# A change to a kernel

A Trainium2 kernel in raw Bass. Each change is traced through the code before it is run; then its result is given, and at the end why.

## The inputs

From the reference program:

~~~python
D_MODEL = 1024
BATCH = 1
SEQ = 512
DEPTH = 2
N_MIXERS = 2
EXPAND = 2
D_INNER = EXPAND * D_MODEL
EPS = 1e-6
GLA_HEADS = 4
GLA_KEY_DIM = D_MODEL // 2
GLA_DK = GLA_KEY_DIM // GLA_HEADS
GLA_DV = D_INNER // GLA_HEADS
GLA_GATE_RANK = 16
GLA_GATE_TAU = 16.0
GLA_CHUNK = 64
GLA_IN = 2 * GLA_KEY_DIM + 2 * D_INNER + GLA_GATE_RANK
S5_GROUP = 16
S5_GROUPS = D_INNER // S5_GROUP
S5_STATE = 64
S5_DT_MIN = 1e-3
S5_DT_MAX = 1e-1
S5_IN = 2 * D_INNER
N_GLA = (DEPTH + 1) // 2
N_S5 = DEPTH // 2
DEPTH_2 = 1
N_META = 16
ROPE_THETA = 10000.0
BLOCK_Q = 128
MLA_HEADS = 8
MLA_Q_RANK = 256
MLA_KV_RANK = 128
MLA_NOPE_DIM = 64
MLA_ROPE_DIM = 32
MLA_QK_DIM = MLA_NOPE_DIM + MLA_ROPE_DIM
MLA_V_DIM = 64
DSA_HEADS = 8
DSA_HEAD_DIM = 64
IDX_HEADS = 8
IDX_DIM = 64
TOPK_MAX = 256
MIX_WIDTH = MLA_HEADS * MLA_V_DIM + DSA_HEADS * DSA_HEAD_DIM
C_IN = sum(IN_SIZES)
D_FF_RAW = -(-8 * D_MODEL // 3)
D_FF = -(-D_FF_RAW // 256) * 256
_drawn_inputs = setup_inputs
def setup_inputs(seed=0):
    out = dict(first_inputs(seed))
    for name, value in second_inputs(seed + 1).items():
        if name != "x":
            out[name + "_2"] = value
    return out
def setup_inputs(seed=0):
    import zlib
    import numpy as np
    out = dict(_drawn_inputs(seed))
    spreads = {}
    factors = {'gla_norm': 3.199,
     'gla_head_gain': 5.782,
     's5_norm': 8.0,
     's5_lam_re': 8.0,
     's5_log_dt': 2.708,
     's5_b_re': 3.427,
     's5_b_im': 3.424,
     's5_c_re': 3.442,
     's5_c_im': 3.415,
     's5_b_glu': 8.0,
     'final_norm': 3.691,
     'attn_norm_g_2': 3.568,
     'mla_q_norm_g_2': 8.0,
     'mla_kv_norm_g_2': 8.0,
     'ffn_norm_g_2': 3.735,
     'final_norm_g_2': 2.783}
    for name, (base, spread) in spreads.items():
        noise = np.random.default_rng([zlib.crc32(name.encode()), seed]).standard_normal(out[name].shape)
        drawn = base * np.exp(spread * noise) if base else spread * noise
        out[name] = __import__('jax').numpy.asarray(drawn.astype(out[name].dtype))
    for name, factor in factors.items():
        out[name] = (out[name] * factor).astype(out[name].dtype)
    return out
~~~

## The kernel

This version passes the check below. Parts that the changes do not touch are left out, as marked.

~~~python
import math
from contextlib import ExitStack
import numpy as np
import concourse.bass as bass
from concourse import mybir
F32 = mybir.dt.float32
I32 = mybir.dt.int32
U32 = mybir.dt.uint32
F32R = mybir.dt.float32r
ALU = mybir.AluOpType
ACT = mybir.ActivationFunctionType
AX_X = mybir.AxisListType.X
P = 128
T = 512
D = 1024
KD = D // P
EPS = 1e-6
GH, GDK, GDV, GCH, GRANK, GTAU = 4, 128, 512, 64, 16, 16.0
DI = 2 * D
KI = DI // P
G_Q, G_K, G_V, G_Z, G_R = 0, 512, 1024, 3072, 5120
NPAIR = T // P
# ... lines 23 to 55 left out
NSLOT = 3
C_ID, C_ONE, C_SM, C_NM, C_NI, C_SG, C_NSG, C_EPS, C_HPI, C_N = 0, 128, 256, 768, 833, 898, 899, 900, 901, 902
C_GM, C_RST = 0, 512
R_C, R_S, R_MC, R_MS, R_P, R_MP, C_CB, R_N = 0, 528, 1056, 1584, 2112, 2240, 2368, 2896
PV_GLA, PV_BG, PV_HG, PV_S5, PV_BGLU, PV_DS, PV_FIN, PV_ATT, PV_GQ, PV_GKV, PV_FFN, PV_FIN2, PV_N = \
# ... lines 61 to 99 left out
        self.t, self.loads, self.slot = t, loads, t % 2
class Plan:
    def __init__(self):
        self.loads, self.tiles, self.last_use, self.value = [], {}, [], []
        self.n, self.count = 0, [0] * NSLOT
        self.size = []
    def load(self, *parts):
        n = len(self.loads)
        self.size.append(max(at + int(np.prod(shape)) for _, at, shape, *_ in parts))
        self.loads.append(parts)
        self.count[n % NSLOT] += 16 * len(parts)
        self.value.append(self.count[n % NSLOT])
        self.last_use.append(None)
        return n
    def tile(self, stage, *loads):
        t = Tile(self.n, loads)
        self.n += 1
        self.tiles.setdefault(stage, []).append(t)
        for n in loads:
            self.last_use[n] = t.t
        return t
def build(nc, a, out):
    w1 = a["gla_w_in"][0].rearrange("(k p) m -> p k m", p=P)
# ... lines 123 to 133 left out
    plan = Plan()
    def pairs(stage, w, c0, n):
        for m in range(0, n, 2):
            ld = plan.load((w[:, :, c0 + m * P:c0 + (m + 2) * P], 0, (KD, 2 * P)))
            plan.tile(stage, ld)
            plan.tile(stage, ld)
    def singles(stage, w, n):
        for m in range(n):
            plan.tile(stage, plan.load((w[:, :, m * P:(m + 1) * P], 0, (KI, P))))
    def token_major(stage, w, c0, n, tiles):
        for m in range(n):
            lds = [plan.load((w[:, 4 * j:4 * j + 4, c0 + m * T:c0 + (m + 1) * T], 0, (4, T))) for j in range(2)]
            for _ in range(tiles):
# ... lines 147 to 153 stand in the diff
    s5_load = {}
    def s5_tile(stage, m):
        if (stage, m // 2) not in s5_load:
            c0 = (DI if stage == "s5_z" else 0) + (m // 2) * 2 * P
            w = wg2[:, 0:GA] if stage == "glu_a" else w2
            s5_load[stage, m // 2] = plan.load((w[:, :, c0:c0 + 2 * P], 0, (KD, 2 * P)))
        plan.tile(stage, s5_load[stage, m // 2])
# ... lines 161 to 166 left out
    for stage, m in S5_LAST:
# ... lines 168 to 171 left out
    s5_used = [sum(plan.last_use[n] < tiles_[0].t for n in range(S5_END)) for tiles_ in
               [[plan.tiles[tile[0]][tile[1]] for tile in BESIDE[b] if tile] for b in range(NBATCH)]]
    LOWS = [range(s5_used[b - 1] + 3 if b else S5_LOAD + 3, s5_used[b] + 3) for b in range(NBATCH)]
    VALUE_LOADS = [plan.tiles["gla_v"][2 * m].loads[1] for m in range(1, 4)]
# ... lines 176 to 183 left out
    plan.tile("kk", ld)
    plan.tile("ckv", ld)
# ... lines 186 to 192 left out
    for _ in range(2):
        plan.tile("uqr", ld)
    for _ in range(MH // 2):
        plan.tile("uqn", ld)
    wkv = wukv.rearrange("p (h m) -> p h m", h=MH)
    ld = plan.load((wkv[:, :, 0:MNOPE], 0, (MH, MNOPE)), (wkv[:, :, MNOPE:P], MH * MNOPE, (MH, MV)))
    for _ in range(MH // 2):
        plan.tile("ukn", ld)
    for _ in range(3):
        plan.tile("ukvv", ld)
    pairs("attn_out", wo3, 0, KD)
    for m in range(KF):
        ld = plan.load((wga[:, :, m * P:(m + 1) * P], 0, (KD, P)), (wup[:, :, m * P:(m + 1) * P], KD * P, (KD, P)))
        plan.tile("ffn_up", ld)
    for m in range(KD):
        plan.tile("ffn_down", *[plan.load((wdn[:, 11 * j:11 * j + 11, m * P:(m + 1) * P], 0, (11, P))) for j in range(2)])
    tiles = plan.tiles
    HALVES = [t.loads[0] for stage in ("gla_v", "vs", "ffn_down") for t in tiles[stage] if plan.last_use[t.loads[0]] == t.t]
# ... lines 211 to 230 left out
    with ExitStack() as ctx:
# ... lines 232 to 236 left out
        def place(name, shape, at=None, dt=F32):
            size = int(np.prod(shape[1:])) * 4
            off = (top[0] if at is None else at) + 31 & -32
            t = nc.alloc_sbuf_tensor_at(name, list(shape), dt, offset=off)
            if at is None:
                top[0] = off + size
            ends.append(off + size)
            return t, off + size
# ... lines 245 to 248 left out
        ring_lo, _ = place("ring_lo", [P, NSLOT, SLOT], ring_off, F32R)
# ... lines 250 to 252 left out
        pv = keep("pv", [P, PV_N])
# ... lines 254 to 257 left out
        hrs = keep("hrs", [P, GH * NPAIR])
# ... lines 259 to 265 left out
        XT = keep("XT", [P, KD, T])
        lo = top[0] + 31 & -32
        K1 = 1024
        HTh, _ = place("HTh", [P, KD, T], lo, F32R)
        HTl, _ = place("HTl", [P, KD, T], lo + 16 * K1, F32R)
        QG, _ = place("QG", [P, GH, T], lo + 32 * K1)
        KG, _ = place("KG", [P, GH, T], lo + 40 * K1)
        LA, _ = place("LA", [P, GH, T], lo + 48 * K1)
        ATT = LA
        KE, _ = place("KE", [P, NPAIR, GH * GDK], lo + 56 * K1)
        V, _ = place("V", [P, NPAIR, DI], lo + 64 * K1)
        xtok, _ = place("xtok", [P, NPAIR, D], lo + 64 * K1)
        o = lo + 96 * K1
        WG, o = place("WG", [P, T], o)
        R16, o = place("R16", [P, T], o)
# ... lines 281 to 286 stand in the diff
        O, _ = place("O", [P, NPAIR, KI, P], lo + 64 * K1)
        Ol, _ = place("Ol", [P, NPAIR, KI, P], lo + 64 * K1, F32R)
        Oh, _ = place("Oh", [P, KI, T], lo + 96 * K1, F32R)
        SZ, _ = place("SZ", [P, 2, T], lo + 32 * K1)
        hsum, _ = place("hsum", [P, GH, T], lo + 40 * K1)
        gmask, o = place("gmask", [P, T], lo + 128 * K1)
        dec, _ = place("dec", [P, GH, NCH], o)
# ... lines 294 to 299 left out
        TPg, o = place("TPg", [P, 8, P], o)
        assert o <= lo + 128 * K1
        r8f8, _ = place("r8f8", [P, 2, P], pvr_off)
# ... lines 303 to 329 left out
        rs5, _ = place("rs5", [P, T], lo + 124 * K1)
        M_tmp, _ = place("M_tmp", [P, BG, NB1], lo + 128 * K1)
        YB, YIN = sq[:, 0, 0:T], sq[:, 1, 0:T]
        SZ5 = [rs1[:, 0:T], ssq[:, 0:T]]
        Z, _ = place("Z", [P, KI, T], lo + 16 * K1)
        Zl = [place("Zl0", [P, KI // 2, T], lo + 64 * K1, F32R)[0], place("Zl1", [P, KI // 2, T], lo, F32R)[0]]
        Ul, _ = place("Ul", [P, KI, T], lo + 64 * K1, F32R)
        Uh, _ = place("Uh", [P, KI - GA, T], lo + 96 * K1, F32R)
        UAh, _ = place("UAh", [P, GA, T], lo, F32R)
        UAl, _ = place("UAl", [P, GA, T], lo + 48 * K1, F32R)
        ygate, _ = place("ygate", [P, T], lo + 128 * K1)
# ... lines 341 to 355 left out
        OAh, _ = place("OAh", [P, KD, T], u2_lo, F32R)
# ... lines 357 to 368 left out
        CK, _ = place("CK", [P, T2], att_lo)
# ... lines 370 to 378 left out
        QR, _ = place("QR", [P, 2, T], oa_lo)
# ... lines 380 to 386 left out
        OAl, _ = place("OAl", [P, KD, T], oa_lo, F32R)
        PT2, o = place("PT2", [P, 2, TPAD], o)
        U3h, _ = place("U3h", [P, KD, T], lo, F32R)
        U3l, o = place("U3l", [P, KD, T], att_lo, F32R)
        HF, _ = place("HF", [P, KF, T], o)
# ... lines 392 to 396 left out
        FO, _ = place("FO", [P, KD, T], lo)
        OT, _ = place("OT", [P, NPAIR, D], att_lo)
        PS = ctx.enter_context(nc.psum_tensor("PS", [P, 4, 512], F32))
        PA = ctx.enter_context(nc.psum_tensor("PA", [P, 4, 512], F32))
        def sem(name):
            return ctx.enter_context(nc.semaphore(name))
        landed = [sem(f"landed{i}") for i in range(NSLOT)]
        tile_done = sem("tile_done")
        slot_free = [sem("slot_free0"), sem("slot_free1")]
        con_in, pv_in, wg_in, out_done = sem("con_in"), sem("pv_in"), sem("wg_in"), sem("out_done")
        ident_in, x_in = sem("ident_in"), [sem(f"x_in{i}") for i in range(NPAIR)]
        pv_ps, pv_sb, r16_ready = sem("pv_ps"), sem("pv_sb"), sem("r16_ready")
        rs_ps = sem("rs_ps")
        squares_summed, half_used = sem("squares_summed"), sem("half_used")
        whi_ready, wlo_ready = sem("whi_ready"), sem("wlo_ready")
        val_ready, xhi_ready, xlo_ready = sem("val_ready"), sem("xhi_ready"), sem("xlo_ready")
        xT_ps, xT_even, xT_odd = sem("xT_ps"), sem("xT_even"), sem("xT_odd")
        sq_ready, sq_used, std_ready, rstd_ready, normed = (
            sem("sq_ready"), sem("sq_used"), sem("std_ready"), sem("rstd_ready"), sem("normed"))
        act_chain, dve_chain, pool_chain = sem("act_chain"), sem("dve_chain"), sem("pool_chain")
        wg_zero, gate_ps, gate_ev, gl_ready, la_ready, ex_ready, de_ready, kx_ready, qkg_ready, ke_ready = (
            sem("wg_zero"), sem("gate_ps"), sem("gate_ev"), sem("gl_ready"), sem("la_ready"), sem("ex_ready"),
            sem("de_ready"), sem("kx_ready"), sem("qkg_ready"), sem("ke_ready"))
        hsq_ready, hsq_used, hsum_ps, hstd_ready, hrstd_ready, hrows_ps, zg_ready, zsil_ready = (
            sem("hsq_ready"), sem("hsq_used"), sem("hsum_ps"), sem("hstd_ready"), sem("hrstd_ready"), sem("hrows_ps"),
            sem("zg_ready"), sem("zsil_ready"))
        keT_ps, keT_sb, att_ps, att_sb, kv_ps, S_ready, o_ps = (
            sem("keT_ps"), sem("keT_sb"), sem("att_ps"), sem("att_sb"), sem("kv_ps"), sem("S_ready"), sem("o_ps"))
        par_in, gx_ready, tp_ready, pt_ps, pt_sb, pw_ready, sin_ready = (
            sem("par_in"), sem("gx_ready"), sem("tp_ready"), sem("pt_ps"), sem("pt_sb"), sem("pw_ready"), sem("sin_ready"))
        u_out = [sem(f"u_out{i}") for i in range(4)]
        ub_in, y_out, y_in = [sem("ub_in_even"), sem("ub_in_odd")], sem("y_out"), sem("y_in")
# ... lines 429 to 435 stand in the diff
            sem("km_ready"), sem("v_ps"), sem("m_ready"), sem("y_ps"), sem("y_sb"))
        frac_ready, rot_ready, dk_ready, rot_used, yd_ready, gelu_done = (
            sem("frac_ready"), sem("rot_ready"), sem("dk_ready"), sem("rot_used"), sem("yd_ready"), sem("gelu_done"))
        def x_bank(k):
            return PS[:, k, :] if k < 4 else PA[:, k - 4, :]
        ident = con[:, C_ID:C_ID + P]
        ones = con[:, C_ONE:C_ONE + P]
        def read_out(eng, tile):
            eng.wait_ge(slot_free[tile.slot], tile.t // 2 + 1)
        mt_in, mt_ps, mt_sb, rt_in, pad_zero = sem("mt_in"), sem("mt_ps"), sem("mt_sb"), sem("rt_in"), sem("pad_zero")
        ro_ps, ro_read, roped, kr_copied, pb_zero = sem("ro_ps"), sem("ro_read"), sem("roped"), sem("kr_copied"), sem("pb_zero")
        wi_ps, wi_ready, idx_ps, relu_ready, acc_used = (
            sem("wi_ps"), sem("wi_ready"), sem("idx_ps"), sem("relu_ready"), sem("acc_used"))
        score_ps, reduced, exp_ready, rsum_ready, p_ready = (
            sem("score_ps"), sem("reduced"), sem("exp_ready"), sem("rsum_ready"), sem("p_ready"))
        pT_ps, pT_sb, pv_out_ps, oa_ready = sem("pT_ps"), sem("pT_sb"), sem("pv_out_ps"), sem("oa_ready")
        silu_ready, fo_ready, ot_ps, ot_copied, ot_first, ot_second = (
            sem("silu_ready"), sem("fo_ready"), sem("ot_ps"), sem("ot_copied"), sem("ot_first"), sem("ot_second"))
        g12_ready, sq2_ready, squares2_summed, var_ready, rows_used = (
            sem("g12_ready"), sem("sq2_ready"), sem("squares2_summed"), sem("var_ready"), sem("rows_used"))
        mg_ready, mh_ready, ml_ready, ki_copied, gate_ready, h_ready = (
            sem("mg_ready"), sem("mh_ready"), sem("ml_ready"), sem("ki_copied"), sem("gate_ready"), sem("h_ready"))
# ... lines 458 to 495 left out
        def slot_view(n, shape, at=0, of=None):
            size = int(np.prod(shape))
            v = (ring if of is None else of)[:, n % NSLOT, at:at + size]
            return v.rearrange("p (k m) -> p k m", k=shape[0]) if len(shape) == 2 else v
        def parts_view(n, shape, at=0):
            return slot_view(n, shape, at, ring_hi), slot_view(n, shape, at, ring_lo)
        def both(pair, *index):
            return tuple(x[index] for x in pair)
# ... lines 504 to 546 left out
        def pe_program(pe):
            def weights_in(n):
                low_parts(pe, n)
            def open_tile(tile):
                weights_in(tile.loads[0])
                if tile.t >= 2:
                    pe.wait_ge(slot_free[tile.slot], tile.t // 2)
# ... lines 554 to 557 left out
            def feature_tile(tile, weights, rhs, nk, width=T, rows=P, split=None, beside=None):
                open_tile(tile)
                for k in range(nk):
                    if split:
                        pe.wait_ge(xlo_ready, SPLITS[split][0] + k + 1)
                    w, x = weights(k), rhs(k)
                    if width == T:
                        m = product(PS[0:rows, 2 * tile.slot, 0:T], w, x, k == 0, k == nk - 1)
                    else:
                        for h in range(2):
                            m = product(PS[0:rows, 2 * tile.slot + h, 0:HALF], w, tuple(y[:, h * HALF:(h + 1) * HALF] for y in x),
                                        k == 0, k == nk - 1)
                    if k == nk - 1:
                        m.then_inc(tile_done, 1)
                    if beside:
                        beside(k)
            def pair_stage(stage, rhs, width=T, split=None, then=None, beside=None, between=None):
                first = tiles[stage][:2] if split else []
                for tile in first:
                    open_tile(tile)
                for k in range(KD if split else 0):
                    pe.wait_ge(xlo_ready, SPLITS[split][0] + k + 1)
                    for i, tile in enumerate(first):
                        w = parts_view(tile.loads[0], (KD, 2 * P))
                        m = product(PS[:, 2 * tile.slot, 0:T], both(w, slice(None), k, slice(i * P, (i + 1) * P)), rhs(k),
                                    k == 0, k == KD - 1)
                        if k == KD - 1:
                            m.then_inc(tile_done, 1)
                    if between:
                        between(k)
                for i, tile in enumerate(tiles[stage]):
                    if i >= len(first):
                        w = parts_view(tile.loads[0], (KD, 2 * P))
                        feature_tile(tile, lambda k: both(w, slice(None), k, slice((i % 2) * P, (i % 2 + 1) * P)), rhs, KD, width,
                                     beside=beside and (lambda k: beside(i, k)))
                    if then and (i > 0 or not first):
                        for done_i in (0, 1) if first and i == 1 else (i,):
                            then(done_i)
# ... lines 596 to 602 left out
            def token_stage(stage, x, ntiles, then=None):
                for i, tile in enumerate(tiles[stage]):
                    first = 2 * (i % ((ntiles + 1) // 2))
                    count = min(2, ntiles - first)
                    for j in range(2):
                        open_tile(tile) if j == 0 else weights_in(tile.loads[1])
                        w = parts_view(tile.loads[j], (4, T))
                        for b in range(count):
                            for k in range(4):
                                m = product(PS[:, 2 * tile.slot + b, :], x(4 * j + k, first + b), both(w, slice(None), k),
                                            j == 0 and k == 0, j == 1 and k == 3)
                        if j == 0:
                            half_done(tile, m)
                        else:
                            m.then_inc(tile_done, 1)
                        if then:
                            then(i, j)
# ... lines 620 to 637 left out
            for tt in range(NPAIR):
                pe.wait_ge(x_in[tt], 16)
                for k in range(KD):
                    m = pe.transpose(x_bank(k)[:, tt * P:(tt + 1) * P], xtok[:, tt, k * P:(k + 1) * P], ident)
# ... lines 642 to 647 left out
            HTp = (HTh, HTl)
            first = tiles["gla_q"][:2]
            wh, wl = parts_view(first[0].loads[0], (KD, 2 * P))
            pe.wait_ge(whi_ready, 1)
            pe.wait_ge(xT_even, 2)
            for k in range(KD):
                pe.wait_ge(xlo_ready, SPLITS["gla"][0] + k + 1)
                for i, tile in enumerate(first):
                    for x in HTp:
# ... lines 657 to 659 left out
            for i, tile in enumerate(first):
                for k in range(KD):
                    m = pe.matmul(PS[:, 2 * tile.slot, 0:T], wl[:, k, i * P:(i + 1) * P], HTh[:, k, :], start=False, stop=k == KD - 1)
                m.then_inc(tile_done, 1)
            for i, tile in enumerate(tiles["gla_q"][2:]):
                w = parts_view(tile.loads[0], (KD, 2 * P))
# ... lines 666 to 698 stand in the diff
                        n = KV_COUNT[c, h]
                        if n > 2:
                            pe.wait_ge(S_ready, n - 2)
                        r = slice((c % 2) * GCH, (c % 2) * GCH + GCH)
                        pe.matmul(PA[:, (n - 1) % 2, :], KE[r, tt, h * P:(h + 1) * P], V[r, tt, h * GDV:(h + 1) * GDV],
# ... lines 704 to 706 left out
            for tt in range(NPAIR):
                for h in range(GH):
                    if h + 1 < GH:
# ... lines 710 to 715 stand in the diff
                    for e in range(4):
                        dst = PA[:, 2 + no % 2, e * P:(e + 1) * P]
                        es = slice(h * GDV + e * P, h * GDV + (e + 1) * P)
                        m = pe.matmul(dst, V[:, tt, es], ATT[:, h, tt * P:(tt + 1) * P], start=True, stop=False)
                        for c in range(max(2 * tt, 1), 2 * tt + 2):
                            r = slice((c % 2) * GCH, (c % 2) * GCH + GCH)
                            m = pe.matmul(dst[:, r], S[:, (c - 1) % 3, es], QG[:, h, c * GCH:(c + 1) * GCH],
# ... lines 723 to 725 left out
            def head_sums():
                pe.wait_ge(hsq_used, GH * NPAIR)
                for h in range(GH):
# ... lines 729 to 732 left out
            def head_rows():
                pe.wait_ge(hrstd_ready, 1)
                for h in range(GH):
                    for tt in range(NPAIR):
# ... lines 737 to 743 stand in the diff
            def dense(stage, m, k0, k1):
                tile = tiles[stage][m]
                if k0 == 0:
                    open_tile(tile)
                w = parts_view(tile.loads[0], (KD, 2 * P))
                for k in range(k0, k1):
# ... lines 750 to 753 left out
                    x = fresh(k) if stage == "glu_a" else both((HT5h, HT5l), slice(None), k)
                    ins = product(PS[:, 2 * tile.slot, 0:T], both(w, slice(None), k, slice((m % 2) * P, (m % 2 + 1) * P)),
                                  x, k == 0, k == KD - 1)
                if k1 == KD:
                    ins.then_inc(tile_done, 1)
            def c_to_columns(b):
# ... lines 760 to 762 left out
                pe.transpose(PS[:, 3, 0:P], CN[:, b % 2, 0:P], ident)
                pe.transpose(PS[:, 3, P:2 * P], CN[:, b % 2, SP_:SP_ + P], ident).then_inc(c_ps, 1)
# ... lines 765 to 1074 left out
        def act_program(act):
# ... lines 1076 to 1111 left out
            def split_weights(upto):
                while done[0] <= min(upto, len(plan.loads) - 1):
                    n = done[0]
                    done[0] += 1
                    act.wait_ge(landed[n % NSLOT], plan.value[n])
                    act.activation(ring_hi[:, n % NSLOT, 0:plan.size[n]], ring[:, n % NSLOT, 0:plan.size[n]], ACT.Copy)\
                        .then_inc(whi_ready, 1)
            def high(name, i, src, dst):
                if name in VALS:
                    act.wait_ge(val_ready, VALS[name] + i + 1)
                act.activation(dst, src, ACT.Copy).then_inc(xhi_ready, 1)
# ... lines 1123 to 1125 left out
            def evac(tile, dst, func=ACT.Copy, rows=P, **kw):
                split_weights(tile.loads[-1] + 1)
                act.wait_ge(tile_done, tile.t + 1)
# ... lines 1129 to 1147 left out
            act.activation(pv[:], PA[:, 3, 3 * P:3 * P + PV_N], ACT.Copy).then_inc(pv_sb, 1)
            act.wait_ge(pv_sb, 1)
            def input_tile(k):
                act.wait_ge(xT_ps, k + 1)
                act.activation(XT[:, k, :], x_bank(k), ACT.Copy).then_inc(xT_odd, 1)
            def input_high(k):
                act.wait_ge(*((xT_odd, (k + 1) // 2) if k % 2 else (xT_even, k // 2 + 1)))
                act.activation(HTh[:, k, :], XT[:, k, :], ACT.Copy, scale=pv[:, PV_GLA + k:PV_GLA + k + 1]).then_inc(xhi_ready, 1)
            split_weights(0)
            act.dma_start(con[:, C_SM:C_N], a["shape_constants"][:, C_SM:C_N]).then_inc(con_in, 16)
            act.dma_start(gmask[:], a["chunk_constants"][:, C_GM:C_GM + T]).then_inc(con_in, 16)
# ... lines 1159 to 1182 left out
            for i, tile in enumerate(tiles["gla_k"]):
                evac(tile, KG[:, i, :])
            split_weights(tiles["gla_r"][0].loads[-1] + 1)
            def value(i):
                tile = tiles["gla_v"][i]
                split_weights(tile.loads[-1] + 1)
                act.wait_ge(tile_done, tile.t + 1)
                for b in range(2):
                    tt = (i % 2) * 2 + b
                    m = act.activation(V[:, tt, (i // 2) * T:(i // 2 + 1) * T], PS[:, 2 * tile.slot + b, :], ACT.Copy, scale=rsc[:, tt:tt + 1])
# ... lines 1193 to 1195 left out
            split_weights(tiles["gla_v"][0].loads[1])
            act.wait_ge(rstd_ready, NORMS["gla"][1] + 1)
            for h in range(GH):
                act.wait_ge(gate_ps, h + 1)
                link(act.activation(LA[:, h, :], PA[:, h, :], ACT.Identity, bias=pv[:, PV_BG + h:PV_BG + h + 1]))
                act.nop().then_inc(gate_ev, 1)
# ... lines 1202 to 1207 left out
                if h > 0:
                    act.wait_ge(qkg_ready, h)
                act.activation(ex_p[:], LA[:, h, :], ACT.Exp, scale=1.0 / GTAU).then_inc(ex_ready, 1)
                act.activation(ex_n[:], LA[:, h, :], ACT.Exp, scale=-1.0 / GTAU).then_inc(ex_ready, 1)
                act.wait_ge(de_ready, h + 1)
                act.activation(kend[:, h, :], kend[:, h, :], ACT.Exp, scale=1.0 / GTAU).then_inc(kx_ready, 1)
# ... lines 1214 to 1227 stand in the diff
                for h in range(GH):
                    act.wait_ge(o_ps, n + 1)
                    act.activation(O[:, tt, 4 * h:4 * h + 4, :], PA[:, 2 + n % 2, :].rearrange("p (e c) -> p e c", e=4), ACT.Copy)
# ... lines 1231 to 1234 left out
            split_weights(tiles["gla_z"][0].loads[-1] + 1)
            act.wait_ge(hsum_ps, 1)
            act.activation(hrs[:], PA[:, 0, 0:GH * NPAIR], ACT.Sqrt, scale=1.0 / GDV, bias=con[:, C_EPS:C_EPS + 1]).then_inc(hstd_ready, 1)
            def output_high(i):
                act.wait_ge(val_ready, VALS["o"] + i + 1)
                act.activation(by_pair(Oh[:, i, :]), O[:, :, i, :], ACT.Copy).then_inc(xhi_ready, 1)
            for i, tile in enumerate(tiles["gla_z"]):
# ... lines 1242 to 1247 left out
            act.wait_ge(pt_ps, 1)
            for i in range(2):
                act.activation(PT[:, 4 * i:4 * i + 4, :].rearrange("p a b -> p (a b)"), PS[:, 1 + 2 * i, :], ACT.Copy).then_inc(pt_sb, 1)
# ... lines 1251 to 1254 left out
            for i, tile in enumerate(tiles["gla_out"]):
# ... lines 1256 to 1259 left out
                act.wait_ge(tile_done, tile.t + 1)
# ... lines 1261 to 1269 left out
            def z_tile(m):
                read_out(act, tiles["s5_z"][m])
                act.activation(SZ5[m % 2], SZ5[m % 2], ACT.Silu).then_inc(zs_ready, 1)
                act.wait_ge(zs_ready, m + 1)
                act.dma_start(z_dram[m * P:(m + 1) * P, :], SZ5[m % 2]).then_inc(z_out[m % 2], 16)
            def part_tile(m):
                tile = tiles["glu_a"][m]
                n = KI + m
                act.wait_ge(tile_done, tile.t + 1)
                act.wait_ge(z_out[n % 2], 16 * (n // 2))
                act.activation(SZ5[n % 2], PS[:, 2 * tile.slot, :], ACT.Copy).then_inc(slot_free[tile.slot], 1)
# ... lines 1281 to 1286 left out
            def columns(b):
# ... lines 1288 to 1290 left out
                act.activation(CZ[:, b % 2, :], PS[:, 3, 0:2 * P], ACT.Copy).then_inc(cz_sb, 1)
# ... lines 1292 to 1301 left out
            def b_rows(b, h):
# ... lines 1303 to 1305 left out
                act.activation(WB[:, 4 * h:4 * h + 4, :], PS[:, 1, :].rearrange("p (g m) -> p g m", g=4), ACT.Copy).then_inc(wb_sb, 1)
# ... lines 1307 to 1316 left out
            def outputs_of(b):
# ... lines 1318 to 1320 left out
                act.activation(YB, PA[:, 0, :], ACT.Copy).then_inc(y_sb, 1)
# ... lines 1322 to 1550 left out
            for i, tile in enumerate(tiles["ffn_down"]):
# ... lines 1552 to 1555 left out
                if i == 5:
                    act.wait_ge(ot_ps, 4)
                    for tt in range(NPAIR):
                        act.activation(OT[:, tt, 0:T], PA[:, tt, :], ACT.Copy).then_inc(ot_copied, 1)
                act.wait_ge(tile_done, tile.t + 1)
# ... lines 1561 to 1567 left out
            for tt in range(NPAIR):
                act.activation(OT[:, tt, 0:T], OT[:, tt, 0:T], ACT.Copy, scale=rsc[:, tt:tt + 1]).then_inc(ot_first, 1)
        def dve_program(dve):
# ... lines 1571 to 1613 left out
            dve.memset(WG[:], 0.0).then_inc(wg_zero, 1)
            def low_weights(n):
                at = slice(0, plan.size[n])
                dve.wait_ge(whi_ready, n + 1)
                tt(ring_lo[:, n % NSLOT, at], ring[:, n % NSLOT, at], ring_hi[:, n % NSLOT, at].bitcast(F32), ALU.subtract).then_inc(wlo_dve, 1)
            def input_tile(k):
                dve.wait_ge(xT_ps, k + 1)
                dve.tensor_copy(XT[:, k, :], x_bank(k)).then_inc(xT_even, 1)
            def input_low(k):
                dve.wait_ge(xhi_ready, SPLITS["gla"][0] + k + 1)
                stt(out=HTl[:, k, :], in0=XT[:, k, :], scalar=pv[:, PV_GLA + k:PV_GLA + k + 1], in1=HTh[:, k, :].bitcast(F32),
# ... lines 1625 to 1639 left out
                sum_squares("gla", i)
            scales("gla", T)
            link(dve.tensor_copy(rs1[:], scale_rows(T)))
            for stage, dst in (("gla_q", QG), ("gla_k", KG)):
# ... lines 1644 to 1649 stand in the diff
            read_out(dve, tile)
            dve.nop().then_inc(r16_ready, 1)
            dve.wait_ge(con_in, 48)
            for h in range(GH):
# ... lines 1654 to 1661 left out
                dve.tensor_tensor(kend[:, h, :].rearrange("p (c t) -> p c t", t=GCH), last.broadcast_to([P, NCH, GCH]), la3,
# ... lines 1663 to 1665 left out
                link(dve.scalar_tensor_tensor(out=QG[:, h, :], in0=QG[:, h, :], scalar=GDK ** -0.5, in1=ex_p[:],
                                              op0=ALU.mult, op1=ALU.mult))
                dve.wait_ge(kx_ready, h + 1)
                dve.tensor_tensor(kend[:, h, :], kend[:, h, :], KG[:, h, :], ALU.mult).then_inc(ke_ready, 1)
                dve.wait_ge(ke_ready, h + 1)
                dve.tensor_tensor(KG[:, h, :], KG[:, h, :], ex_n[:], ALU.mult).then_inc(qkg_ready, 1)
                if h == 1:
                    low_weights(VALUE_LOADS[0])
            dve.wait_ge(qkg_ready, GH)
# ... lines 1675 to 1705 left out
            dve.wait_ge(gx_ready, 1)
            expm1(g[0], g[1], g[2], g[3], g[4], gi[:])
            mul(g[3], g[3], g[4])
# ... lines 1709 to 1714 stand in the diff
            link(ts(g[10], g[9], -1.0, 1.0, ALU.mult, ALU.add))
            tp = [TPg[:, i, 0:SP_] for i in range(8)]
            mul(tp[0], g[4], g[10])
            mul(tp[1], g[4], g[8])
# ... lines 1719 to 1736 left out
            mul(g[13], g[13], g[13])
            mul(tp[6], g[13], g[13])
            link(ts(g[13], g[7], float(TB), None, ALU.mult))
# ... lines 1740 to 1751 stand in the diff
                here = sq[:, n % 2, :]
                link(tt(here[:, 0:2 * P], here[:, 0:2 * P], here[:, 2 * P:4 * P], ALU.add))
                tt(hsum[:, h, tp * P:(tp + 1) * P], here[:, 0:P], here[:, P:2 * P], ALU.add).then_inc(hsq_used, 1)
            summed_heads = 0
            for n, (c, h) in enumerate(KV_ORDER):
                step = GH * (c // 2) + h
# ... lines 1758 to 1761 left out
                if c >= 3:
                    dve.wait_ge(o_ps, GH * ((c - 2) // 2) + h + 1)
# ... lines 1764 to 1771 left out
            for n in range(summed_heads, GH * NPAIR):
# ... lines 1773 to 1775 left out
            def gate(i):
                tile = tiles["gla_z"][i]
                dve.wait_ge(tile_done, tile.t + 1)
# ... lines 1779 to 1821 left out
            for i, tile in enumerate(tiles["gla_out"]):
# ... lines 1823 to 1831 left out
                dve.wait_ge(tile_done, tile.t + 1)
                dve.tensor_tensor(XT[:, i, :], XT[:, i, :], PS[:, 2 * tile.slot, :], ALU.add).then_inc(slot_free[tile.slot], 1)
# ... lines 1834 to 2122 left out
            for n, rounds in zip(range(FIRST_QS, len(ROTATIONS)), (5, 5, 4, 4, 4, 4, 3, 2, 1, 0, 0)):
                rotate(n)
                select(rounds)
                if n == FIRST_QR - 1:
                    dve.wait_ge(roped, FIRST_QR)
                    dve.wait_ge(tile_done, tiles["vs"][-1].t + 1)
                    dve.tensor_copy(Km[MNOPE:MQK, :, :], KR[MNOPE:MQK, :].unsqueeze(1).broadcast_to([MROPE, MH, T2])).then_inc(kr_copied, 1)
            for tile in tiles["ukvv"]:
                i = tile.t - tiles["ukvv"][0].t
                nb = 2 if i < 2 else 1
                dve.wait_ge(tile_done, tile.t + 1)
# ... lines 2134 to 2174 left out
            for i, tile in enumerate(tiles["attn_out"]):
                dve.wait_ge(tile_done, tile.t + 1)
                tt(XT[:, i, :], XT[:, i, :], PS[:, 2 * tile.slot, :], ALU.add).then_inc(slot_free[tile.slot], 1)
# ... lines 2178 to 2185 left out
            for i, tile in enumerate(tiles["ffn_up"]):
                dve.wait_ge(tile_done, tile.t + 1)
# ... lines 2188 to 2192 left out
                read_out(dve, tile)
                tt(HF[:, i, :], HF[:, i, :], SF[:, i % 2, :], ALU.mult).then_inc(h_ready, 1)
            low("h", KF - 1, HF[:, KF - 1, :], hfh(KF - 1), HFl[:, KF - 1, :])
            for i, tile in enumerate(tiles["ffn_down"]):
                sum_squares("fin2", i - 1)
                dve.wait_ge(tile_done, tile.t + 1)
                tt(XT[:, i, :], XT[:, i, :], PS[:, 2 * tile.slot, :], ALU.add).then_inc(slot_free[tile.slot], 1)
                read_out(dve, tile)
                ts(FO[:, i, :], XT[:, i, :], pv[:, PV_FIN2 + i:PV_FIN2 + i + 1], None, ALU.mult).then_inc(fo_ready, 1)
# ... lines 2202 to 2205 left out
            for j in range(NPAIR):
                ts(OT[:, j, T:D], PA[:, j, :], rsc[:, j:j + 1], None, ALU.mult).then_inc(ot_second, 1)
        def pool_program(pool):
            pool.dma_start(glr[:], a["s5_lam_re"][0]).then_inc(par_in, 16)
# ... lines 2210 to 2216 stand in the diff
                    n = done[0]
                    done[0] += 1
                    if n in DVE_LOADS:
                        continue
                    at = slice(0, plan.size[n])
                    pool.wait_ge(whi_ready, n + 1)
                    pool.tensor_tensor(ring_lo[:, n % NSLOT, at], ring[:, n % NSLOT, at], ring_hi[:, n % NSLOT, at].bitcast(F32),
                                       ALU.subtract).then_inc(wlo_ready, 1)
                    low_parts(pool, n)
            split_weights(S5_LOAD)
            pool.wait_ge(pw_ready, 1)
            pool.wait_ge(tile_done, tiles["gla_out"][-1].t + 1)
            def factor(i, b):
                return PW[:, i, :, b * BG:(b + 1) * BG].rearrange("p k g -> p g k").unsqueeze(3).broadcast_to([P, BG, TB, SGRP])
            def rows(ap):
                return ap.rearrange("p (g j) -> p g j", g=BG).unsqueeze(2).broadcast_to([P, BG, TB, SGRP])
# ... lines 2233 to 2270 left out
        def sp_program(sp):
            def factor_loads(b):
                gs = slice(b * BG, (b + 1) * BG)
                if b == 0:
                    sp.wait_ge(tile_done, tiles["gla_z"][-1].t + 1)
# ... lines 2276 to 2307 left out
            for n, parts in enumerate(plan.loads):
                if n >= NSLOT:
                    if n - NSLOT in HALVES:
                        sp.wait_ge(half_used, HALVES.index(n - NSLOT) + 1)
                    else:
                        sp.wait_ge(tile_done, plan.last_use[n - NSLOT] + 1)
                for src, at, shape, *cols in parts:
                    dst = slot_view(n, shape, at)
                    sp.dma_start(dst[:, :, cols[0]] if cols else dst, src).then_inc(landed[n % NSLOT], 16)
# ... lines 2317 to 2319 left out
                if n == S5_LOAD + 2:
                    for tile in tiles["gla_out"][-2:]:
                        read_out(sp, tile)
                    sp.dma_start(xt_dram.rearrange("(k p) n -> p k n", p=P), XT[:]).then_inc(xt_out, 16)
# ... lines 2324 to 2380 left out
~~~

## The check

Each version is built for the chip and then run in the instruction-level simulator with its race detector on. The run must end, and the outputs must be finite and agree with the reference within bounds. A version can fail by a data race, a semaphore race, a deadlock, NaN or inf, wrong values, a read of memory that it has not written, or a refusal by the build. The simulator fills memory that was never written with NaN and refuses most reads of bytes that still belong to an earlier tile.

## Change 1, to the kernel above

~~~diff
--- before.py
+++ after.py
@@ -147,7 +147,7 @@
                 plan.tile(stage, *lds)
     pairs("gla_q", w1, G_Q, 4)
     pairs("gla_k", w1, G_K, 4)
-    plan.tile("gla_r", plan.load((w1[:, :, G_R + GRANK - P:G_R + GRANK], 0, (KD, P))))
+    plan.tile("gla_r", plan.load((w1[:, :, G_R - GRANK:G_R + GRANK], 0, (KD, 2 * GRANK))))
     token_major("gla_v", w1, G_V, 4, 2)
     pairs("gla_z", w1, G_Z, KI)
     singles("gla_out", wo1, KD)
@@ -281,6 +281,7 @@
         la_e, o = place("la_e", [P, T], o)
         ex_p, o = place("ex_p", [P, T], o)
         ex_n, o = place("ex_n", [P, T], o)
+        wr, _ = place("wr", [P, KD, 2 * GRANK], o - 2 * K1)
         kend, o = place("kend", [P, GH, T], o)
         rst, o = place("rst", [P, T], o)
         S, _ = place("S", [P, 3, GH * GDV], lo + 96 * K1)
@@ -429,7 +430,7 @@
         z_out, z_in, xt_out, xt_in = [sem("z_out0"), sem("z_out1")], [sem(f"z_in{i}") for i in range(4)], sem("xt_out"), sem("xt_in")
         km_zero, gz_ready, wlo_dve, w_dve = sem("km_zero"), sem("gz_ready"), sem("wlo_dve"), sem("w_dve")
         part_in, sig_ready = [sem("part_in0"), sem("part_in1")], sem("sig_ready")
-        rs5_used, zs_ready = sem("rs5_used"), sem("zs_ready")
+        rs5_used, zs_ready, wr_ready = sem("rs5_used"), sem("zs_ready"), sem("wr_ready")
         small_in = [sem("small_in0"), sem("small_in1")]
         c_ps, cz_sb, bf_ready, b_ps, wb_sb, w_ready, k_ps, km_ready, v_ps, m_ready, y_ps, y_sb = (
             sem("c_ps"), sem("cz_sb"), sem("bf_ready"), sem("b_ps"), sem("wb_sb"), sem("w_ready"), sem("k_ps"),
@@ -666,33 +667,41 @@
                 feature_tile(tile, lambda k: both(w, slice(None), k, slice(i * P, (i + 1) * P)), lambda k: both(HTp, slice(None), k), KD)
             norm_sums("gla", T)
             pair_stage("gla_k", lambda k: both(HTp, slice(None), k), then=lambda i: norm_rows("gla", T) if i == 0 else None)
-            w = parts_view(tiles["gla_r"][0].loads[0], (KD, P))
-            feature_tile(tiles["gla_r"][0], lambda k: both(w, slice(None), k), lambda k: both(HTp, slice(None), k), KD)
-            pe.wait_ge(wg_in, 16)
-            pe.wait_ge(r16_ready, 1)
-            for h in range(GH):
-                pe.matmul(PA[:, h, :], WG[:, h * P:(h + 1) * P], R16[:], start=True, stop=True).then_inc(gate_ps, 1)
-            token_stage("gla_v", lambda k, b: both(HTp, slice(None), k, slice(b * P, (b + 1) * P)), NPAIR)
-            for h in range(GH):
-                pe.wait_ge(gate_ev, h + 1)
-                pe.wait_ge(ke_ready, h + 1)
-                for tt in range(NPAIR):
-                    m = pe.transpose(PA[:, h, tt * P:(tt + 1) * P], kend[:, h, tt * P:(tt + 1) * P], ident)
-                m.then_inc(keT_ps, 1)
-            for h in range(GH):
-                pe.wait_ge(qkg_ready, h + 1)
-                pe.wait_ge(keT_sb, h + 1)
-                for tt in range(NPAIR):
-                    s = slice(tt * P, (tt + 1) * P)
-                    m = pe.matmul(PA[:, h, s], KG[:, h, s], QG[:, h, s], start=True, stop=True)
-                m.then_inc(att_ps, 1)
-            read_out(pe, tiles["gla_v"][-1])
-            read_out(pe, tiles["gla_v"][-2])
+            tile = tiles["gla_r"][0]
+            open_tile(tile)
+            pe.wait_ge(wr_ready, 1)
+            for k in range(0, KD, 4):
+                for q in range(4):
+                    m = pe.matmul(PS[32 * q:32 * q + 32, 2 * tile.slot, 0:T], wr[:, k + q, :], XT[:, k + q, :], start=k == 0, stop=k == 4)
+            m.then_inc(tile_done, 1)
+            def gates():
+                pe.wait_ge(wg_in, 16 * 4)
+                pe.wait_ge(r16_ready, 1)
+                for h in range(GH):
+                    pe.matmul(PA[:, h, :], WG[:, h * P:(h + 1) * P], R16[:], start=True, stop=True).then_inc(gate_ps, 1)
+            def turned_keys():
+                for h in range(GH):
+                    pe.wait_ge(gate_ev, h + 1)
+                    pe.wait_ge(ke_ready, h + 1)
+                    for tt in range(NPAIR):
+                        m = pe.transpose(PA[:, h, tt * P:(tt + 1) * P], kend[:, h, tt * P:(tt + 1) * P], ident)
+                    m.then_inc(keT_ps, 1)
+            def inner_products():
+                for h in range(GH):
+                    pe.wait_ge(qkg_ready, h + 1)
+                    pe.wait_ge(keT_sb, h + 1)
+                    for tt in range(NPAIR):
+                        s = slice(tt * P, (tt + 1) * P)
+                        m = pe.matmul(PA[:, h, s], KG[:, h, s], QG[:, h, s], start=True, stop=True)
+                    m.then_inc(att_ps, 1)
+            token_stage("gla_v", lambda k, b: both(HTp, slice(None), k, slice(b * P, (b + 1) * P)), NPAIR,
+                        then=lambda i, j: {(0, 0): gates, (5, 0): turned_keys, (6, 0): inner_products}.get((i, j), lambda: None)())
             pe.wait_ge(att_sb, GH)
-            pe.wait_ge(tp_ready, 1)
-            for i in range(8):
-                m = pe.transpose(PS[:, 1 + 2 * (i // 4), (i % 4) * P:(i % 4 + 1) * P], TPg[:, i, :], ident)
-            m.then_inc(pt_ps, 1)
+            def turned_parameters():
+                pe.wait_ge(tp_ready, 1)
+                for i in range(8):
+                    m = pe.transpose(PS[:, 1 + 2 * (i // 4), (i % 4) * P:(i % 4 + 1) * P], TPg[:, i, :], ident)
+                m.then_inc(pt_ps, 1)
             def additions_of(tt, h):
                 for c in (2 * tt, 2 * tt + 1):
                     if c < NCH - 1:
@@ -710,6 +719,9 @@
                         additions_of(tt, h + 1)
                     elif tt + 1 < NPAIR:
                         additions_of(tt + 1, 0)
+                    if tt == 0 and h == 1:
+                        read_out(pe, tiles["gla_v"][-2])
+                        read_out(pe, tiles["gla_v"][-1])
                     if no >= 2:
                         pe.wait_ge(hsq_ready, no - 1)
                     pe.wait_ge(S_ready, KV_COUNT[2 * tt, h])
@@ -737,7 +749,7 @@
                         n = h * NPAIR + tt
                         m = pe.matmul(PA[:, h, tt * P:(tt + 1) * P], hrs[:, n:n + 1].broadcast_to([P, P]), ident, start=True, stop=True)
                 m.then_inc(hrows_ps, 1)
-            pair_stage("gla_z", lambda k: both(HTp, slice(None), k), then=lambda i: head_rows() if i == 0 else None,
+            pair_stage("gla_z", lambda k: both(HTp, slice(None), k), then=lambda i: {0: head_rows, 2: turned_parameters}.get(i, lambda: None)(),
                        beside=lambda i, k: head_sums() if i == 0 and k == 4 else None)
             single_stage("gla_out", lambda k: (Oh[:, k, :], Ol[:, :, k, :]), split="o")
             pe.wait_ge(pt_sb, 2)
@@ -1214,14 +1226,15 @@
                 value(h)
             for i in range(4, 8):
                 value(i)
+                if i == 4:
+                    for h in range(GH):
+                        act.wait_ge(keT_ps, h + 1)
+                        act.activation(KE[:, :, h * P:(h + 1) * P], PA[:, h, :].rearrange("p (t d) -> p t d", t=NPAIR), ACT.Copy)\
+                            .then_inc(keT_sb, 1)
                 if i == 5:
                     act.wait_ge(gx_ready, 1)
                     act.activation(gt[:, 8, :], gt[:, 7, :], ACT.Sin, scale=TWO_PI).then_inc(sin_ready, 1)
                     act.activation(gt[:, 9, :], gt[:, 7, :], ACT.Sin, scale=TWO_PI / 2).then_inc(sin_ready, 1)
-            for h in range(GH):
-                act.wait_ge(keT_ps, h + 1)
-                act.activation(KE[:, :, h * P:(h + 1) * P], PA[:, h, :].rearrange("p (t d) -> p t d", t=NPAIR), ACT.Copy)\
-                    .then_inc(keT_sb, 1)
             link(act.activation(warm[:], con[:, C_EPS:C_EPS + 1], ACT.Sqrt))
             n = 0
             for tt in range(NPAIR):
@@ -1644,6 +1657,11 @@
                 for i, tile in enumerate(tiles[stage]):
                     read_out(dve, tile)
                     link(tt(dst[:, i, :], dst[:, i, :], rs1[:], ALU.mult))
+                    if stage == "gla_k" and i == 1:
+                        n = tiles["gla_r"][0].loads[0]
+                        dve.wait_ge(landed[n % NSLOT], plan.value[n])
+                        tt(wr[:], slot_view(n, (KD, 2 * GRANK)), pv[:, PV_GLA:PV_GLA + KD].unsqueeze(2).broadcast_to([P, KD, 2 * GRANK]),
+                           ALU.mult).then_inc(wr_ready, 1)
             tile = tiles["gla_r"][0]
             dve.wait_ge(tile_done, tile.t + 1)
             tt(R16[:], PS[:, 2 * tile.slot, 0:T], rs1[:], ALU.mult).then_inc(slot_free[tile.slot], 1)
@@ -1709,6 +1727,9 @@
             link(stt(out=g[5], in0=g[4], scalar=-1.0, in1=g[3], op0=ALU.add, op1=ALU.add))
             link(tt(g[4], g[3], g[4], ALU.add))
             low_weights(VALUE_LOADS[2])
+            for h in range(GH):
+                dve.wait_ge(att_ps, h + 1)
+                dve.copy_predicated(ATT[:, h, :], gmask[:].bitcast(U32), PA[:, h, :]).then_inc(att_sb, 1)
             dve.wait_ge(sin_ready, 2)
             mul(g[9], g[9], g[9])
             link(ts(g[9], g[9], 2.0, None, ALU.mult))
@@ -1740,12 +1761,7 @@
             round_to(g[14], g[13])
             link(tt(tp[7], g[13], g[14], ALU.subtract))
             dve.tensor_copy(TPg[:, :, SP_:P], TPg[:, :, 0:SP_]).then_inc(tp_ready, 1)
-            for h in range(GH):
-                dve.wait_ge(att_ps, h + 1)
-                dve.copy_predicated(ATT[:, h, :], gmask[:].bitcast(U32), PA[:, h, :]).then_inc(att_sb, 1)
             dve.wait_ge(keT_ps, GH)
-            for tile in tiles["gla_v"][-2:]:
-                read_out(dve, tile)
             def head_squares(n):
                 tp, h = n // GH, n % GH
                 dve.wait_ge(hsq_ready, n + 1)
@@ -2210,7 +2226,8 @@
             pool.dma_start(gli[:], a["s5_lam_im"][0]).then_inc(par_in, 16)
             pool.dma_start(gdt[:, 0:1], a["s5_log_dt"][0].rearrange("(g o) -> g o", o=1)).then_inc(par_in, 16)
             pool.wait_ge(wg_zero, 1)
-            pool.dma_start(WG[P - GRANK:P, :], a["gla_w_gate_up"][0]).then_inc(wg_in, 16)
+            for q in range(4):
+                pool.dma_start(WG[2 * GRANK * q + GRANK:2 * GRANK * (q + 1), :], a["gla_w_gate_up"][0]).then_inc(wg_in, 16)
             done = [0]
             def split_weights(upto):
                 while done[0] <= min(upto, len(plan.loads) - 1):
~~~

### Trace

1. The hunks, in order.
 - Plan: the gla_r load narrows from 128 columns to 32 (5104..5135), shape (8, 32).
 - Placement: `wr`, [128, 8, 32] F32, sits at `o - 2 * K1`, inside ex_n.
 - Semaphores: `wr_ready` is added.
 - PE: gla_r becomes eight fp32 matmuls on four 32-partition strips of one PS bank. Gates, key transposes and inner products become callbacks of the gla_v stage. The gla_v read-outs move into the output loop.
 - PE: the TPg transposes (PS banks 1 and 3) move to gla_z, after tile 2.
 - ACT: the KE copies move to after value(4).
 - DVE: a scaled copy into wr is added, the copy_predicated block moves earlier, and two read-outs go.
 - Pool: four WG DMAs, with wg_in awaited at 64.

2. Load arithmetic. w1 has 2·512 + 2·2048 + 16 = 5136 columns, so 5120 + 16 is in bounds. gla_q holds loads 0–1, gla_k 2–3, gla_r 4, gla_v 5–12. Load 4 uses slot 1, landed value 32. DVE waits `landed[n % NSLOT], plan.value[n]`, i.e. 32. Could load 7 raise that semaphore or overwrite the slot during the read? It waits for tile_done 9, signalled after the matmuls, which wait for wr_ready. Closed. The ACT and low-part reads of load 4 stay covered by `open_tile`, which still calls weights_in.

3. wr. WG is at 96–98 KiB, R16 98–100, la_e 100–102, ex_p 102–104, ex_n 104–106 (from lo). wr takes 1 KiB at 104. Does ACT's ex_n write collide with PE's reads? ACT reaches Exp after gate_ps, which follows r16_ready, which follows tile_done of gla_r. Ordered. The first writer of wr is the DVE multiply, completed through wr_ready before PE reads.

4. The gla_r arithmetic. k = 0 gives chunks 0..3 at partitions 0, 32, 64, 96 with start; k = 4 gives chunks 4..7 with stop. Does one strip's start clear another's bits? The Trainium skill's PSUM page makes the zero region the bank times the written 32-partition quadrants, and calls groups in different quadrants independent. Each strip is a full 32-partition quadrant, so no inactive partitions remain. One tile_done on the last matmul is enough: the TensorE page states that matmuls complete in program order. XT is complete: the earlier xlo_ready wait reaches chunk 7, HTl is made from XT after xhi_ready, and xhi_ready follows the XT copies. The gain formerly in HTh is now in wr through `pv[:, PV_GLA:PV_GLA + KD]`, and rs1 still multiplies in R16.

5. Gate matmul. Rank columns land at rows 32q+16..32q+31. Pool writes `WG[2 * GRANK * q + GRANK:2 * GRANK * (q + 1), :]`: rows 16–31, 48–63, 80–95, 112–127, after wg_zero. Rows 0–15 of each strip hold finite z projections against zero weights. Summing over 128 partitions adds the four partial sums. wg_in totals 64 and the wait is 64, so all four DMAs must finish.

6. Callback order. gates runs after gla_v[0], first half. It needs R16 from DVE, whose inputs are gla_k, rs1 and gla_r; none needs gla_v. PA was consumed into rs1 before r16_ready, as in the old order.

7. Does turned_keys at (5, 0) close a cycle? It needs ke_ready 4. DVE's h = 1 trip does load 8's low part, and ACT interleaves value(0..3), whose tiles are all before (5, 0). ACT then finishes value(4), tile t=13, already done, and waits keT_ps, which PE now supplies. Tile t=14 opens at slot_free[0] ≥ 7, met by t=12 in value(3). Load 10's low part lies in unprinted DVE lines, and gla_v[4] needed it before this point in either order. No cycle in the printed lines.

8. inner_products at (6, 0). t=15 opens on slot_free[1] ≥ 7, met by t=13. Load 11 is split by value(4). keT_sb 4 comes from ACT before value(5), so KE's reads of PA end before the overwrite. DVE reaches att_ps after low_weights of load 12, which needs ACT's value(5) to split it. value(5) needs gla_v[5]; the Sin pair needs gx_ready, passed by DVE earlier. Load 12 waits for half_used after gla_v[5]'s first half, issued before turned_keys. PE's second half of gla_v[6] needs low 12, which DVE issues before it waits for att_ps. The chain runs forward, and sin_ready comes from ACT independently of copy_predicated.

9. ATT aliases LA, and copy_predicated leaves unmasked elements alone. The clearing of ATT is not printed; the wait `qkg_ready, GH` precedes the omitted DVE lines and every moved copy. gmask was already awaited through con_in 48. No printed line shows a clearing after the new site.

10. V before the new read-out. additions_of(0, 0..2) read V blocks 0, 1, 2 at tt=0, from value tiles 0, 2, 4. Opening gla_v[6] and gla_v[7] waited for evacuation of tiles 4 and 5. At (0, 1) PE calls additions_of(0, 2), then reads out tiles 6 and 7, then at (0, 2) additions_of(0, 3) reads tile 6. The order is just sufficient. KE is covered by keT_sb.

11. Removed DVE read-outs. Later DVE work writes S at 96–120 KiB and hsum over KG. keT_ps GH remains for kend, att_ps GH covers KG, and kv_ps gates additions. V at 64–96 is not a printed DVE target here.

12. TPg now lives until gla_z tile 2. Its exact offset is left out; it ends by lo+128 KiB. Can S or Oh overwrite it? S ends at 120 KiB, and an overlap cannot be shown from printed lines. Oh spans 96–128 in 2 KiB steps; a TPg ending near 128 would meet only late chunks. output_high(i) waits for val_ready of gate i, which follows tile_done of gla_z[i], so chunks from 3 up are ordered behind the transposes.

13. PS banks 1 and 3: gla_v tiles 6 and 7 used them, both read out by PE at (0, 1). gla_z tiles use only banks 0 and 2. ACT waits for pt_ps after its gla_z loop, so the delayed transposes do not block it. tp_ready comes before DVE's KV loop.

14. Weighing. No printed order produces a fault. The riskiest new access is PE's early V read at additions_of(0, 2), closed by gla_v[6]'s slot_free[1] ≥ 7; the next is the longer TPg life, whose placement is unprinted. The forecast is that the version passes.

Verdict before the run: it passes the check (chance of passing: 80 in 100).

### Result

The version read memory that it had not written, or went out of bounds.

~~~text
RuntimeError: Attempt to read data for sbuf tensor ring_49 (id: 6) accessed memory that's potentially conflicting with
  - ring_lo_50 (line 240, 
~~~

## Trying a fix

The message, cut after "line 240,", says that a read through `ring` met bytes held by `ring_lo`. `ring_lo` is placed at `ring_off`, and the subtraction that makes a low part reads `ring` and writes `ring_lo` at the same slot offsets, so it likely replaces the raw weights. The one new read of `ring` is the DVE multiply into `wr`. Its wait on `landed` shows only that load 4 arrived; by its turn ACT and the low-part writer may have split that load already. Step 2 asked about load 7 overwriting the slot and missed this in-place split. A repair must either hold the split back or rebuild the weight. Adding `ring_hi` and `ring_lo` after `low_parts` works whichever engine made the low part, which left-out `DVE_LOADS` decides. No other printed change reads `ring`.

~~~diff
--- before.py
+++ after.py
@@ -1660,6 +1660,8 @@
                     if stage == "gla_k" and i == 1:
                         n = tiles["gla_r"][0].loads[0]
-                        dve.wait_ge(landed[n % NSLOT], plan.value[n])
-                        tt(wr[:], slot_view(n, (KD, 2 * GRANK)), pv[:, PV_GLA:PV_GLA + KD].unsqueeze(2).broadcast_to([P, KD, 2 * GRANK]),
+                        low_parts(dve, n)
+                        r_high, r_low = parts_view(n, (KD, 2 * GRANK))
+                        link(tt(wr[:], r_high.bitcast(F32), r_low.bitcast(F32), ALU.add))
+                        tt(wr[:], wr[:], pv[:, PV_GLA:PV_GLA + KD].unsqueeze(2).broadcast_to([P, KD, 2 * GRANK]),
                            ALU.mult).then_inc(wr_ready, 1)
             tile = tiles["gla_r"][0]
~~~

The DVE now reads only the two parts, after the low one is complete, and load 7 still waits for tile_done 9 behind `wr_ready`. ACT splits load 4 before it waits for gla_k[2], so the new wait should close no cycle. The sum restores the weight up to the rounding of the low part. Risks are the left-out body of `low_parts`, the bitcast of a rearranged view, and later faults that the early stop hid, above all the longer life of TPg. Chance of passing: 76 in 100.

The patched version passed the check.

The pass confirms that rebuilding the weight from its two parts removes the conflict; it was not run on a chip. It cures the fault, giving up the read of load 4 before its split. "Must either" is too strong: leaving load 4 unsplit is a third way. "Whichever engine" assumes, about left-out lines, that a DVE low part comes earlier in DVE order. The subtraction waiting for `wr_ready` was another place.

## Why change 1 failed

The deciding rule comes from the code and the message: a reader of raw weights must be ordered before the in-place split, or read the split's results after it. Before the change, `whi_ready` put ACT's copy ahead of the subtraction. A chip would be harmed (not run): `wr` could receive residuals, as the Trainium skill's overview says engines run in parallel and order through semaphores.

The trace in hindsight. Step 2 went wrong. It asked "Could load 7 raise that semaphore or overwrite the slot during the read?" and closed on load 7, assuming that only a later DMA could overwrite the slot. Its remark that the ACT and low-part reads "stay covered by `open_tile`" holds against load 7, but says nothing of DVE's new raw read against the low part's write.

Part of the warning was in print: `ring_lo` has an explicit address, `ring_off`, though the placement of `ring` is left out and the message supplies the overlap. The printed subtraction in Pool's `split_weights` waits on `whi_ready` alone. The new DVE reader stood outside that chain. The patched version puts it behind the split with `low_parts(dve, n)`.

Step 3 checked that `wr` is written before PE reads it and that ACT's ex_n write comes later, both of which hold, but not that its source still held raw weights. Step 14 omitted this read from its riskiest accesses, and its sentence "No printed order produces a fault" was false: no printed wait puts the subtraction after the new read.

To carry over. When a change adds a reader of a raw weight slot that another engine later converts in place, check that the conversion is ordered after the new reader as well as after the load and its old readers, or that the reader takes the converted parts after it.
